# Start of the sample-attention steps in the short-convolution phase, placement of the branch-a results, and column order in the final norm

A Trainium2 kernel in Tile, reviewed for correctness before it was run.

## The reference

~~~python
import jax, jax.numpy as jnp
from jax import lax
import numpy as np
D_MODEL = 2048
BATCH = 1
SEQ = 256
DEPTH = 1
DEC_BATCH = 8
DEC_SEQ = 4
PAST_LEN = 2048
PAGE_SIZE = 128
HEAD_DIM = 128
HEADS_PER_GROUP = 4
GROUPS = ((128, 1), (512, 4), (2048, 16))
N_GROUPS = 3
N_ATT_HEADS = N_GROUPS * HEADS_PER_GROUP
ATT_WIDTH = N_ATT_HEADS * HEAD_DIM
ATT_OUT = HEADS_PER_GROUP * HEAD_DIM
BAND = 128
ATT_SCALE = HEAD_DIM ** -0.5
Q_BLOCK = 128
D_CONV = D_MODEL
CONV_W = 3
D_FF = 5632
LN_EPS = 1e-5
ALPHA = (2.0 * DEPTH) ** 0.25
BETA = (8.0 * DEPTH) ** -0.25
kernel_name = 'hybrid_shortconv_dilated_swa_convffn_step'
def _proj_sizes():
    return (D_CONV, D_CONV, D_CONV, ATT_WIDTH, ATT_WIDTH, ATT_WIDTH, D_MODEL, D_MODEL)
def _split_points():
    pts, acc = [], 0
    for s in _proj_sizes()[:-1]:
        acc += s
        pts.append(acc)
    return pts
def _layernorm(x, g, b):
    xf = x.astype(jnp.float32)
    mu = jnp.mean(xf, axis=-1, keepdims=True)
    var = jnp.mean(jnp.square(xf - mu), axis=-1, keepdims=True)
    return ((xf - mu) * lax.rsqrt(var + LN_EPS) * g.astype(jnp.float32) + b.astype(jnp.float32)).astype(x.dtype)
def _causal_dwconv(u, prev, w):
    t = u.shape[1]
    up = jnp.concatenate([prev.astype(u.dtype), u], axis=1)
    y = sum(w[i] * up[:, i:i + t] for i in range(CONV_W))
    return y.astype(u.dtype), up[:, t:]
def _alibi_slopes():
    h = jnp.arange(1, N_ATT_HEADS + 1, dtype=jnp.float32)
    return jnp.exp2(-8.0 * h / N_ATT_HEADS).reshape(N_GROUPS, HEADS_PER_GROUP)
def _dilated_band_prompt(q, k, v, slopes, dil):
    n, s, h, dh = q.shape
    u = s // dil
    nblk = -(-u // Q_BLOCK)
    upad = nblk * Q_BLOCK
    def classes(a, front):
        a = a.reshape(n, u, dil, h, dh).transpose(0, 2, 1, 3, 4)
        return jnp.pad(a, ((0, 0), (0, 0), (front, upad - u), (0, 0), (0, 0)))
    qb = classes(q, 0).reshape(n, dil, nblk, Q_BLOCK, h, dh)
    def windows(a):
        a = classes(a, Q_BLOCK).reshape(n, dil, nblk + 1, Q_BLOCK, h, dh)
        return jnp.concatenate([a[:, :, :-1], a[:, :, 1:]], axis=3)
    kw, vw = windows(k), windows(v)
    qi = jnp.arange(Q_BLOCK)[:, None]
    kj = jnp.arange(2 * Q_BLOCK)[None, :]
    du = Q_BLOCK + qi - kj
    uk = jnp.arange(nblk)[:, None, None] * Q_BLOCK + kj[None] - Q_BLOCK
    valid = (du >= 0) & (du <= BAND) & (uk >= 0)
    bias = slopes[:, None, None] * (dil * du).astype(jnp.float32)[None]
    sc = jnp.einsum('nrbqhd,nrbkhd->nrbhqk', qb, kw).astype(jnp.float32) * ATT_SCALE - bias
    sc = jnp.where(valid[None, None, :, None], sc, -jnp.inf)
    m = jnp.max(sc, axis=-1, keepdims=True)
    p = jnp.exp(sc - m)
    den = jnp.sum(p, axis=-1, keepdims=True)
    o = jnp.einsum('nrbhqk,nrbkhd->nrbqhd', p / den, vw.astype(jnp.float32))
    lse = jnp.swapaxes((m + jnp.log(den))[..., 0], 3, 4)
    def back(a):
        a = a.reshape((n, dil, upad) + a.shape[4:])[:, :, :u]
        a = jnp.swapaxes(a, 1, 2)
        return a.reshape((n, s) + a.shape[3:])
    return back(o), back(lse)
def _dilated_band_sample(q, k_all, v_all, slopes, dil):
    t = q.shape[1]
    l = k_all.shape[1] - t
    j = jnp.arange(BAND + 1)
    idx = l + jnp.arange(t)[:, None] - dil * j[None, :]
    valid = idx >= 0
    idx = jnp.maximum(idx, 0)
    kg = k_all[:, idx]
    vg = v_all[:, idx]
    sc = jnp.einsum('nthd,ntjhd->nhtj', q, kg).astype(jnp.float32) * ATT_SCALE \
        - slopes[:, None, None] * (dil * j).astype(jnp.float32)
    sc = jnp.where(valid, sc, -jnp.inf)
    m = jnp.max(sc, axis=-1, keepdims=True)
    p = jnp.exp(sc - m)
    den = jnp.sum(p, axis=-1, keepdims=True)
    o = jnp.einsum('nhtj,ntjhd->nthd', p / den, vg.astype(jnp.float32))
    lse = jnp.swapaxes((m + jnp.log(den))[..., 0], 1, 2)
    return o, lse
def _layer(x, conv_mix_prev, kv_prev, conv_ffn_prev, w_in, w_conv_mix, w_branch_a, w_branch_b, w_out,
           ln1_g, ln1_b, w_up, w_conv_ffn, w_down, ln2_g, ln2_b):
    n, t, _ = x.shape
    z = jnp.einsum('ntd,de->nte', x, w_in)
    h, gate_b, gate_c, q, k, v, g_a, g_b = jnp.split(z, _split_points(), axis=-1)
    ya, conv_mix_new = _causal_dwconv(gate_c * h, conv_mix_prev, w_conv_mix)
    ya = gate_b * ya
    shp = (n, t, N_GROUPS, HEADS_PER_GROUP, HEAD_DIM)
    q, k, v = q.reshape(shp), k.reshape(shp), v.reshape(shp)
    slopes = _alibi_slopes()
    outs, lses, kv_new = [], [], []
    for g, (win, dil) in enumerate(GROUPS):
        kg, vg = k[:, :, g], v[:, :, g]
        if kv_prev is None:
            o, l = _dilated_band_prompt(q[:, :, g], kg, vg, slopes[g], dil)
        else:
            kg = jnp.concatenate([kv_prev[g][:, :, 0].astype(x.dtype), kg], axis=1)
            vg = jnp.concatenate([kv_prev[g][:, :, 1].astype(x.dtype), vg], axis=1)
            o, l = _dilated_band_sample(q[:, :, g], kg, vg, slopes[g], dil)
        keep = min(win, kg.shape[1])
        kv_new.append(jnp.stack([kg[:, kg.shape[1] - keep:], vg[:, vg.shape[1] - keep:]], axis=2))
        outs.append(o)
        lses.append(l)
    wg = jax.nn.softmax(jnp.stack(lses), axis=0)
    yb = jnp.einsum('gnth,gnthd->nthd', wg, jnp.stack(outs)).reshape(n, t, ATT_OUT).astype(x.dtype)
    mixed = jax.nn.sigmoid(g_a) * (ya @ w_branch_a) + jax.nn.sigmoid(g_b) * (yb @ w_branch_b)
    x1 = _layernorm(ALPHA * x + mixed @ w_out, ln1_g, ln1_b)
    a, b = jnp.split(x1 @ w_up, 2, axis=-1)
    a, conv_ffn_new = _causal_dwconv(a, conv_ffn_prev, w_conv_ffn)
    y = _layernorm(ALPHA * x1 + (jax.nn.silu(a) * b) @ w_down, ln2_g, ln2_b)
    return y, conv_mix_new, kv_new, conv_ffn_new
def setup_inputs(seed: int = 0) -> dict:
    key = jax.random.key(seed)
    ks = jax.random.split(key, 24)
    f32 = jnp.float32
    def nrm(k, shape, scale):
        return jax.random.normal(k, shape, f32) * scale
    col_scale = jnp.concatenate([jnp.full((sz,), sc, f32) for sz, sc in
                                 zip(_proj_sizes(), (BETA, 1.0, 1.0, 1.0, 1.0, BETA, 1.0, 1.0))])
    w_in = nrm(ks[0], (D_MODEL, sum(_proj_sizes())), D_MODEL ** -0.5) * col_scale
    kv_shape = lambda win: (DEC_BATCH, min(win, PAST_LEN), 2, HEADS_PER_GROUP, HEAD_DIM)
    return {
        'x_prompt': nrm(ks[1], (BATCH, SEQ, D_MODEL), 1.0),
        'x_sample': nrm(ks[2], (DEC_BATCH, DEC_SEQ, D_MODEL), 1.0),
        'state_conv_mix': nrm(ks[3], (DEC_BATCH, CONV_W - 1, D_CONV), 1.0),
        'cache_kv0': nrm(ks[4], kv_shape(GROUPS[0][0]), 1.0),
        'cache_kv1': nrm(ks[5], kv_shape(GROUPS[1][0]), 1.0),
        'cache_kv2': nrm(ks[6], kv_shape(GROUPS[2][0]), 1.0),
        'state_conv_ffn': nrm(ks[7], (DEC_BATCH, CONV_W - 1, D_FF), 1.0),
        'w_in': w_in,
        'w_conv_mix': nrm(ks[8], (CONV_W, D_CONV), CONV_W ** -0.5),
        'w_branch_a': nrm(ks[9], (D_CONV, D_MODEL), BETA * D_CONV ** -0.5),
        'w_branch_b': nrm(ks[10], (ATT_OUT, D_MODEL), BETA * ATT_OUT ** -0.5),
        'w_out': nrm(ks[11], (D_MODEL, D_MODEL), BETA * D_MODEL ** -0.5),
        'ln1_g': 1.0 + nrm(ks[12], (D_MODEL,), 0.02),
        'ln1_b': nrm(ks[13], (D_MODEL,), 0.02),
        'w_up': nrm(ks[14], (D_MODEL, 2 * D_FF), BETA * D_MODEL ** -0.5),
        'w_conv_ffn': nrm(ks[15], (CONV_W, D_FF), CONV_W ** -0.5),
        'w_down': nrm(ks[16], (D_FF, D_MODEL), BETA * D_FF ** -0.5),
        'ln2_g': 1.0 + nrm(ks[17], (D_MODEL,), 0.02),
        'ln2_b': nrm(ks[18], (D_MODEL,), 0.02),
    }
def reference(x_prompt, x_sample, state_conv_mix, cache_kv0, cache_kv1, cache_kv2, state_conv_ffn,
              w_in, w_conv_mix, w_branch_a, w_branch_b, w_out, ln1_g, ln1_b,
              w_up, w_conv_ffn, w_down, ln2_g, ln2_b):
    weights = (w_in, w_conv_mix, w_branch_a, w_branch_b, w_out, ln1_g, ln1_b,
               w_up, w_conv_ffn, w_down, ln2_g, ln2_b)
    nb = x_prompt.shape[0]
    zeros_mix = jnp.zeros((nb, CONV_W - 1, D_CONV), x_prompt.dtype)
    zeros_ffn = jnp.zeros((nb, CONV_W - 1, D_FF), x_prompt.dtype)
    y_prompt, cm_p, kv_p, cf_p = _layer(x_prompt, zeros_mix, None, zeros_ffn, *weights)
    y_sample, cm_s, kv_s, cf_s = _layer(x_sample, state_conv_mix, (cache_kv0, cache_kv1, cache_kv2),
                                        state_conv_ffn, *weights)
    return (y_prompt, y_sample, cm_p, kv_p[0], kv_p[1], kv_p[2], cf_p,
            cm_s, kv_s[0], kv_s[1], kv_s[2], cf_s)
_drawn_inputs = setup_inputs
def setup_inputs(seed=0):
    import zlib
    import numpy as np
    out = dict(_drawn_inputs(seed))
    spreads = {}
    factors = {'ln1_g': 7.991, 'ln1_b': 7.592, 'ln2_g': 8.015, 'ln2_b': 8.047}
    for name, (base, spread) in spreads.items():
        noise = np.random.default_rng([zlib.crc32(name.encode()), seed]).standard_normal(out[name].shape)
        drawn = base * np.exp(spread * noise) if base else spread * noise
        out[name] = __import__('jax').numpy.asarray(drawn.astype(out[name].dtype))
    for name, factor in factors.items():
        out[name] = (out[name] * factor).astype(out[name].dtype)
    return out
~~~

## The kernel before

This version passed the check below.

Parts that the change does not touch are left out, as marked.

~~~python
import math
from contextlib import ExitStack
import numpy as np
import concourse.bass as bass
import concourse.tile as tile
from concourse import mybir
from concourse._compat import with_exitstack
F32 = mybir.dt.float32
F32R = mybir.dt.float32r
AF = mybir.ActivationFunctionType
ALU = mybir.AluOpType
AX = mybir.AxisListType
PSUM = bass.MemoryType.PSUM
P = 128
D = 2048
KD = D // P
SEQ = 256
NB, NT = 8, 4
NS = NB * NT
T = SEQ + NS
H = T // 2
HG = H + 1
HX = 2 * HG + 2
FF = 5632
KF = FF // P
HK = KD // 2
THIRDS = (16, 16, 12)
PARTS = (0, 0, 8), (0, 8, 8), (1, 0, 16), (2, 0, 12)
N_COPY, N_LONG = 44, 10
NG, NH = 3, 4
DIL = (1, 4, 16)
BAND = 128
SCALE = P**-0.5
EPS = 1e-5
ALPHA = 2.0**0.25
UW = SEQ + 2 + NB * (NT + 2)
YW = UW - 2
BIG = 1e30
SW = NG * P + NG * NS
NC = 4
NI = SEQ // NC
NW = P // NC
NQ = P // 32
MB = 1 + 2 + 2
SLOPE = [[float(np.float32(2.0 ** (-8.0 * (g * NH + j + 1) / (NG * NH)))) for j in range(NH)] for g in range(NG)]
C_ID = 0
C_SB = C_ID + P
C_BM = C_SB + SW
C_TM = C_BM + NB * NS
C_M0 = C_TM + NT
C_M1 = C_M0 + NG * P
C_W = C_M1 + NG * 2 * P
R_WCM = 0
R_WCF = R_WCM + KD * 3
R_LN = R_WCF + KF * 3
R_SM = R_LN + 4 * KD
R_SF = R_SM + KD * 2 * NB
R_W = R_SF + KF * 2 * NB
NB_QKV = 3 * NG * NH
N_CT = 18
N_REST = 48
N_PIECE = 2
N_WARM = 17
PACE = 12, 13
LATER = 3
N_MOVES = 7
SUM_R = 0, 1, 2, 3
SUM_ALL = 15, 4, 5, 6, 7, 12, 13, 14
AHEAD = 5
PLAIN = range(8, 12)
OUT_ORDER = (0, 2), (2, 1), (3, 2), (5, 2), (7, 3), (15, 1), (10, 2), (12, 2), (14, 1)
N_FILL = 3, 4
MEAN_HI, MEAN_LO, DEV_HI, DEV_LO = range(0, P, 32)
@with_exitstack
def layer_kernel(ctx: ExitStack, tc: tile.TileContext, ins, outs):
    nc = tc.nc
    pe, dve, act, pool, sp = nc.tensor, nc.vector, nc.scalar, nc.gpsimd, nc.sync
    big = ctx.enter_context(tc.tile_pool(name="big", bufs=1))
    wp = ctx.enter_context(tc.tile_pool(name="wp", bufs=3))
    wk = ctx.enter_context(tc.tile_pool(name="wk", bufs=2))
    ps = ctx.enter_context(tc.tile_pool(name="ps", bufs=5, space=PSUM))
    uid = [0]
    def nm(s):
        uid[0] += 1
        return f"{s}_{uid[0]}"
    def sb(pl, shape, tag, dt=F32, bufs=None):
        return pl.tile(shape, dt, tag=tag, name=nm(tag), bufs=bufs)
    def acc(half=H):
        return sb(ps, [P, half, 2], "acc")
    def h2(ap):
        return ap.rearrange("p (h a) -> p h a", h=2)
    def h3(ap):
        return ap.rearrange("p k (h a) -> p k h a", h=2)
    def t2(ap):
        return ap.rearrange("p (a h) -> p h a", h=2)
    def att(cols=512):
        return sb(ps, [P, cols], "att", bufs=2)
    def f32(ap):
        return ap.bitcast(F32)
    loads, to_copy = [0], [0]
    w_load = [None]
    steps_on = [False]
    no_sync = mybir.DependencyInfo(mybir.DependencyClass.NoSync, mybir.DependencyReason.DATA)
    def behind(i, after):
        tc.add_manual_dep(i.ins, after.ins.name, no_sync, reason="pace")
    copies = [(outs["o_rest"][n], ins["rest"][n]) for n in range(N_REST)]
    copies += [(outs["o_" + c][n], ins[c][n]) for n in range(N_CT) for c in ("ck", "cv")]
    def copy_rest(after):
        if copies:
            behind(sp.dma_start(*copies.pop()), after)
    w_split = []
    def half_block(st, k0, n):
        hi = sb(wp, [P, HK, P], "whi", F32R, bufs=4)
        lo = sb(wp, [P, HK, P], "wlo", F32R, bufs=4)
        w_split[:] = split(hi[:, :n, :], lo[:, :n, :], st[:, k0 : k0 + n, :])
        return hi, lo, n
    def weight_list():
        for b in range(3, NB_QKV + 3 * KD):
            yield ins["w_in"][b], KD
        for gate, w, nk in ((0, "w_a", KD), (KD, "w_b", NH)):
            for i in range(KD):
                yield ins["w_in"][NB_QKV + 3 * KD + gate + i], KD
                yield ins[w][i], nk
        for i in range(KD):
            yield ins["w_out"][i], KD
        f = 0
        for third, k0, nf in PARTS:
            for _ in range(2 * nf):
                yield ins["w_up"][f], KD
                f += 1
            n = THIRDS[third] * P
            wd = sum(THIRDS[:third]) * KD * P * P
            for _ in range(KD):
                block = ins["w_down"][wd : wd + n * P].rearrange("(p c) -> p c", p=P)
                yield block[:, k0 * P : (k0 + nf) * P], nf
                wd += n * P
    w_left = weight_list()
    def prepare():
        src, nk = next(w_left, (None, 0))
        if nk == 0:
            return
        st = sb(wp, [P, KD, P], "wst")
        src = src.rearrange("p (k c) -> p k c", c=P)
        loads[0] += 1
        for k0 in range(0, nk, HK if loads[0] == 1 else nk):
            k = slice(k0, k0 + (HK if loads[0] == 1 else nk))
            d = sp.dma_start(st[:, k, :], src[:, k])
        w_load[0] = d
        if loads[0] >= 20 and nk >= N_LONG:
            to_copy[0] += nk
            if to_copy[0] >= N_COPY:
                to_copy[0] -= N_COPY
                copy_rest(d)
        w_ready.append([half_block(st, k0, min(HK, nk - k0)) for k0 in range(0, nk, HK)])
    last_mm = [None]
    prompt = [None, 0]
    soon, some_time = [], []
    def some_moves(n):
        for _ in range(n):
            for todo in (soon, some_time):
                if todo:
                    todo.pop(0)()
                    break
    def prompt_step():
        some_moves(N_MOVES)
        if prompt[0]:
            prompt[1] -= 1
            if prompt[1] <= 0:
                prompt[1] = next(prompt[0], None)
                if prompt[1] is None:
                    prompt[0] = None
    def next_block():
        w = w_ready.pop(0)
        if not w_ready:
            prepare()
        return w
    def product(x):
        w = next_block()
        if steps_on[0]:
            next(steps, None)
        o = acc(x[0].shape[-1])
        mms(o, w, x)
        prompt_step()
        return o.rearrange("p a h -> p h a")
    def two_products(x, nk):
        w = [next_block() for _ in range(2)]
        o = [acc() for _ in range(2)]
        for of in (range(nk - 1), range(nk - 1, nk)):
            for n in range(2):
                mms(o[n], w[n], x, of)
        for t in o:
            yield t.rearrange("p a h -> p h a")
    def mms(out, w, x, of=range(KD)):
        nk = sum(n for _, _, n in w)
        k = 0
        for hi, lo, n in w:
            for c in range(n):
                if k not in of:
# ... lines 199 to 208 left out
    ones_p = sb(big, [P, P], "ones_p", F32R)
    pool.memset(f32(ones_d), 1.0 / D)
    pool.memset(f32(ones_p), 1.0 / P)
    zero = sb(wk, [P, T], "cy", F32R, bufs=2)
    dve.memset(f32(zero), 0.0)
    o = sb(ps, [P, T], "acc")
# ... lines 215 to 222 left out
    w_two_hi = sb(big, [P, 2, KD, P], "yal", F32R)
    w_two_lo = [sb(wk, [P, 2, HK, P], "cache", F32R, bufs=3) for _ in range(2)]
    w_in_two = ins["w_in"][0:2].rearrange("b p (k c) -> p b k c", c=P)
    w_one = sb(wp, [P, KD, P], "wst")
    w_one_hi, w_one_lo = ([sb(wp, [P, HK, P], n, F32R, bufs=4) for _ in range(2)] for n in ("whi", "wlo"))
    w_in_one = ins["w_in"][2].rearrange("p (k c) -> p k c", c=P)
    for k0 in range(0, KD, N_PIECE):
        k = slice(k0, k0 + N_PIECE)
        if k0 == N_PIECE:
            i_table = act.copy(sb(wk, [P, 2], "wgb", bufs=2), f32(zero[:, :2]))
        i_x = (act if k0 <= N_PIECE else sp).dma_start(xs[:, k], x_in[:, k])
        if k0 == N_PIECE:
# ... lines 235 to 305 left out
    o_squares = m_all[0]
    dd_all = sb(big, [P, KD * T], "dd")
    n = (2 + NC) * P
    late = dd_all[:, : n + MB * P].rearrange("p (b k) -> p b k", k=P)
    v_of = [v_two[0], v_two[1], v_two[0], late[:, : 2 + NC]]
    sT_of = [sT] * (NH - 1) + [late[:, 2 + NC :]]
    out_of = [(o_two, o_squares, oT)] * (NH - 1) + [(late[:, 0:2], late[:, 2:4], dd_all[:, 4 * P : 6 * P])]
    prm = sb(big, [P, R_W], "prm")
    ident = cst[:, C_ID : C_ID + P]
# ... lines 315 to 322 left out
    def load_distances():
        for h, c0 in ((0, C_M0), (1, C_M1)):
            nk = (1 + h) * P
            m = ins["cst"][:, c0 : c0 + NG * nk].rearrange("(i c) (g k) -> c i g k", c=NC, g=NG)
            for c in range(NC):
                at = slice(c * NW, (c + 1) * NW)
                behind(sp.dma_start(m_near[h][at], m[c, :, 0]), w_load[0])
                behind(sp.dma_start(m_all[h][at], m[c, :, 1:]), w_load[0])
        pool.memset(m_far[:, 0], BIG)
        pool.memset(s_all[:, 1, far_keys(0) :], 0.0)
        for h in range(2):
            for c in range(NC):
                at = slice(c * NW, (c + 1) * NW)
                pool.tensor_copy(
                    m_far[at, h, :, : (1 + h) * NW], m_all[h][at].rearrange("p g (i c) -> p c g i", c=NC)[:, c]
                )
# ... lines 339 to 346 left out
    def to_features(j):
        o_two, o_squares, oT = out_of[j]
        squares(o_squares, o_two)
        for c in range(NC):
            to = oT.rearrange("p (a h i c) -> p a c h i", a=2, h=2, c=NC // 2)[:, c % 2, c // 2]
            for d in range(0, P, 32):
                move(some_time, (c * 32, d), to[d : d + 32], o_squares[c * 32 : (c + 1) * 32, :, d : d + 32], True)
        some_time.append(lambda: split(h2(ybh[:, j])[:, :, :P], h2(ybl[:, j])[:, :, :P], h2(oT)))
    o_next = []
    def output_row():
# ... lines 357 to 374 left out
    def move(todo, quadrants, out, src, on_dve=False):
        if len(set(quadrants)) == 1:
            pool.tensor_copy(out, src)
        elif on_dve:
            todo.append(lambda: behind(dve.tensor_copy(out, src), w_split[1]))
# ... lines 380 to 391 left out
    def prompt_attention(j, q, kT, vT):
# ... lines 393 to 410 left out
        for h in range(2):
            near = (1 + h) * P
            for g in range(NG):
                out, by, src = (
                    far_part(s[h][:, near:], h, g), by_half(m_far[:, h, g - 1, : (1 + h) * NW]), far_part(s3[h][:, near:], h, g)
                ) if g else (s[h][:, :near], m_near[h], s3[h][:, :near])
                dve.scalar_tensor_tensor(out, by, -SLOPE[g][j] / SCALE, src, ALU.mult, ALU.add)
        sums = []
        for h in range(2):
            st = sb(wk, [P, 4], "st", bufs=4)
            dve.reduce_max(st[:, 0:1], s[h], AX.X)
            dve.tensor_scalar_mul(st[:, 1:2], st[:, 0:1], -SCALE)
# ... lines 423 to 441 left out
        o_next.append((j, v, sums))
    kv = dd_all[:, : 2 * 2 * NG * T].rearrange("p (b c g t) -> p b c g t", b=2, c=2, g=NG)
    sw = [dd_all[:, 2 * 2 * NG * T :], sb(wk, [P, (NB + 1) * NH * NS], "sw", bufs=1)]
    n_half = NH * NT * P // 2
    n = (2 + NC + MB) * P
    halves = [dd_all[:, n + h * n_half : n + (h + 1) * n_half] for h in range(2)]
    def far_tile(tile, w, sums, b):
        n = NH // 2
# ... lines 450 to 463 left out
    def weighted(part, on_act):
# ... lines 465 to 467 left out
        if on_act:
# ... lines 469 to 471 left out
            return
        behind(pool.tensor_tensor(o, t, w.unsqueeze(3).broadcast_to([P, *n]), ALU.mult), w_split[1])
    def folded(part):
        t, _, _, out = part
        behind(dve.tensor_reduce(
            out, t.rearrange("p (a b q c) -> p a b q c", a=out.shape[1], b=out.shape[2], c=32), AX.X, ALU.add,
            apply_transpose=True,
        ), w_split[1])
    def sample_steps():
# ... lines 481 to 518 left out
        def scores():
            dve.tensor_tensor(s[:, : NG * P], s[:, : NG * P], sbias[:, : NG * P], ALU.add)
            dve.tensor_tensor(s[:, NG * P :], ps_s[0], sbias[:, NG * P :], ALU.add)
            st = sb(wk, [P, 4], "st", bufs=4)
            dve.reduce_max(st[:, 0:1], s, AX.X)
            dve.tensor_scalar_mul(st[:, 1:2], st[:, 0:1], -SCALE)
# ... lines 525 to 537 left out
            for g in range(NG):
                row += four_parts(po, sums_v[g], start=g == 0, stop=False)
            for j in range(NH):
                at = slice(j * NS, (j + 1) * NS)
                row += [
                    pe.matmul(po[d : d + 32, at], vn[:, j, d : d + 32], sTn[:, at], start=False, stop=j == NH - 1)
                    for d in range(0, P, 32)
                ]
            in_a_row(row)
            split(*(h3(t)[:, :, :, P:] for t in (ybh, ybl)), po.rearrange("p (j a h) -> p j h a", j=NH, h=2))
        for i, o in enumerate(range(0, P, 32)):
            if i == 1:
                dve.tensor_tensor(sel, ident[:, :32], ident[:, 32:64], ALU.add)
            elif i:
                dve.tensor_tensor(sel, sel, ident[:, o : o + 32], ALU.add)
        todo = {}
        def at(n, what, *args):
            todo.setdefault(n, []).append((what, args))
        tiles = {}
        def load(which, n):
            tiles[which, n] = t = sb(wk, [P, 2048], "cache", bufs=3)
            behind(sp.dma_start(t, ins[which][n]), w_load[0])
        parts = {}
        def multiply(u, h, which, n, t):
            w, sums = (q_s, sums_k) if which == "ck" else (sT.rearrange("p g (j r) -> p g j r", j=NH), sums_v)
            if h:
                pass
            elif n < 2:
                parts[u] = list(near_tile(tiles[which, n], w[:, 0], sums[0], t, n * NB // 2))
            else:
                g, b = 1 + (n - 2) // NB, (n - 2) % NB
                parts[u] = list(far_tile(tiles[which, n], w[:, g], sums[g], b))
            weighted(parts[u][h], h == 1)
        def fold(u, h):
            folded(parts[u][h])
        near = [(n, t) for n in range(2) for t in range(NT)]
        far = [(n, 0) for n in range(2, N_CT)]
        u = 0
        now = LATER
        for which, order in (("ck", far + near), ("cv", near + far)):
            for i, (n, t) in enumerate(order):
                for h in range(2):
                    when = now + (2 * i + h) * PACE[0] // PACE[1]
                    if t == h == 0:
                        at(when - LATER, load, which, n)
                    at(when, multiply, u, h, which, n, t)
                    at(when + 1, fold, u, h)
                u += 1
            if which == "ck":
                for d, what in ((2, key_sums), (4, scores)):
                    at(when + d, what)
                for d, blocks in (
                    ((3, 3, 4, 4), scores_by_row), ((6, 6, 7, 7), weights_by_key), ((14, 15, 16), new_values),
                ):
                    what = by_fours(blocks)
                    for n in d:
                        at(when + n, what)
                now = when + 9
        at(when + 3, output)
        first = {load: 0, fold: 1, scores: 3}
        for n in range(when + 4):
            for what, args in sorted(todo.get(n, ()), key=lambda a: first.get(a[0], 2)):
                what(*args)
            yield
    steps = sample_steps()
    q_first = first_three()
    for j in range(NH):
        for g in range(NG):
            q = (q_first.pop(0) if q_first else product(x)).rearrange("p h a -> p (a h)")
            act.copy(
                q_all[:, j, g].rearrange("p (h c i) -> p h c i", h=2, c=NC),
                q[:, :SEQ].rearrange("p (h i c) -> p h c i", h=2, c=NC),
            )
            act.copy(q_s[:, g, j], q[:, SEQ:])
            if j == 1 and g == 1:
                load_distances()
            elif j == 1:
                for dst, src in ((prm, ins["prm"]),) if g else ((cst, ins["cst"][:, :C_BM]),):
                    behind(sp.dma_start(dst, src), w_load[0])
            steps_on[0] = j * NG + g >= NH * NG - 1 - LATER
    for j in range(NH):
        kT, vT = (kv[:, j % 2, c] for c in range(2))
        for g in range(NG):
            for t in (kT, vT):
                o = product(x)
                act.copy(t[:, g, :].rearrange("p (a h) -> p a h", h=2), o.rearrange("p h a -> p a h"))
                if t is kT and g:
                    act.copy(
                        k_class[:, g - 1].rearrange("p (b h) i -> p h b i", h=2),
                        o[:, :, :P].rearrange("p h (i b) -> p h b i", b=NC // 2),
                    )
        pool.tensor_copy(k_s[:, :, j, :], kT[:, :, SEQ:])
        pool.tensor_copy(v_s[:, j], vT[:, :, SEQ:])
        act.dma_start(outs["o_k"][j].rearrange("p (g t) -> p g t", g=NG), kT)
        act.dma_start(outs["o_v"][j].rearrange("p (g t) -> p g t", g=NG), vT)
        prompt[:] = [prompt_attention(j, q_all[:, j], kT, vT), 0]
        prompt_step()
    def conv_in(u, state):
        pool.memset(u[:, 0:2], 0.0)
        tail = u[:, SEQ + 2 :].rearrange("p (b r) -> p b r", b=NB)
        pool.tensor_copy(tail[:, :, 0:2], prm[:, state : state + 2 * NB].rearrange("p (b r) -> p b r", b=NB))
        return u[:, 2 : SEQ + 2], tail[:, :, 2:]
    def conv(u, w0):
        y = sb(wk, [P, YW], "cy", bufs=2)
        act.activation(y, u[:, :YW], AF.Copy, scale=prm[:, w0 : w0 + 1])
        for i in (1, 2):
            dve.scalar_tensor_tensor(y, u[:, i : i + YW], prm[:, w0 + i : w0 + i + 1], y, ALU.mult, ALU.add)
        return y
    def of_tokens(p, s):
        return t2(p), s.rearrange("p b (r h) -> p h b r", h=2)
    def of_halves(t):
        return t[:, :, :P], t[:, :, P:].rearrange("p h (b r) -> p h b r", b=NB)
    def last_rows(dst, u):
        pool.tensor_copy(dst[:, 0:2], u[:, SEQ : SEQ + 2])
        return pool.tensor_copy(
            dst[:, 2:].rearrange("p (b r) -> p b r", b=NB),
            u[:, SEQ + 2 :].rearrange("p (b r) -> p b r", b=NB)[:, :, NT:],
        )
    def gated(out, y, o, add=None):
        yt = y[:, SEQ : SEQ + NB * (NT + 2)].rearrange("p (b r) -> p b r", b=NB)
        for a, b, c in zip(of_halves(h2(out)), of_tokens(y[:, :SEQ], yt[:, :, 2:]), of_halves(o)):
            if add is None:
                dve.tensor_tensor(a, b, c, ALU.mult)
            elif len(a.shape) == 3:
                dve.scalar_tensor_tensor(a, c, add, b, ALU.add, ALU.mult)
            else:
                for h in range(2):
                    dve.scalar_tensor_tensor(a[:, h], c[:, h], add, b[:, h], ALU.add, ALU.mult)
    cm = sb(big, [P, KD, 2 + 2 * NB], "cm")
    for i in range(KD):
        ph = product(x)
        h = sb(wk, [P, T], "h", bufs=2)
        act.copy(h2(h), ph)
        pc = product(x)
        u = sb(wk, [P, UW + 2], "u", bufs=2)
        up, us = conv_in(u[:, :UW], R_SM + i * 2 * NB)
        for a, b, c in zip(of_tokens(up, us), of_halves(h2(h)), of_halves(pc)):
            dve.tensor_tensor(a, b, c, ALU.mult)
        last_rows(cm[:, i], u[:, :UW])
        y = conv(u, R_WCM + i * 3)
        pb = product(x)
        if i == 0:
            yah, yal = (sb(big, [P, KD, T], n, F32R) for n in ("yah", "yal"))
        ya = sb(wk, [P, T], "ya", bufs=2)
        gated(ya, y, pb)
        split(yah[:, i], yal[:, i], ya)
    sp.dma_start(outs["o_cm"].rearrange("p (k r) -> p k r", k=KD), cm)
    ma = dd_all.rearrange("p (k t) -> p k t", t=T)
    for i in range(KD):
        pg = product(x)
        sg = sb(wk, [P, T], "h", bufs=2)
        act.activation(h2(sg), pg, AF.Sigmoid)
        o = product((h3(yah), h3(yal)))
        dve.tensor_tensor(h2(ma[:, i]), h2(sg), o, ALU.mult)
    for _ in steps:
        pass
    steps_on[0] = False
    mxh = sb(big, [P, KD, T], "yah", F32R)
    mxl = sb(big, [P, KD, T], "yal", F32R)
    for i in range(KD):
        pg = product(x)
        sg = sb(wk, [P, T], "h", bufs=2)
        act.activation(h2(sg), pg, AF.Sigmoid)
        o = product((h3(ybh), h3(ybl)))
        m = sb(wk, [P, T], "ya", bufs=2)
        dve.tensor_tensor(h2(m), h2(sg), o, ALU.mult)
        pool.tensor_tensor(m, m, ma[:, i], ALU.add)
        split(mxh[:, i], mxl[:, i], m)
    dd = sb(big, [P, KD, T], "dd")
    lw = sb(wk, [P, 7, T], "cache", bufs=3)
    class Norm:
        def __init__(self, g, b, tail):
            self.g, self.b, self.tail = g, b, tail
            self.s1, self.s2, self.c = (lw[:, k] for k in range(3))
        def first(self, d):
            hi = sb(wk, [P, T], "ya", F32R, bufs=2)
            act.copy(hi, d)
            p = att(T)
            pe.matmul(p, ones_p, hi, start=True, stop=True)
            act.copy(h2(self.c) if self.tail else self.c, t2(p) if self.tail else p)
            dve.tensor_tensor(d, d, p, ALU.subtract)
        def add(self, i, d):
            last = i == KD - 1
            q = self.s2 if i == 0 else sb(wk, [P, T], "cy", bufs=2)
            act.activation(q, d, AF.Square)
            i_sum = None
            if i == 0:
                i_sum = pool.tensor_copy(self.s1, d)
            elif not last or not self.tail:
                pool.tensor_tensor(self.s1, self.s1, d, ALU.add)
                i_sum = pool.tensor_tensor(self.s2, self.s2, q, ALU.add)
            if i == KD - 2:
                act.activation(lw[:, 3, 0:1], q[:, 0:1], AF.Abs_reciprocal_sqrt)
            if i == KD - 1 - self.tail:
                self.w = w = sb(big, [P, 4, T], "ybl", F32R)
                split(w[:, 0:2], w[:, 2:4], lw[:, 0:2])
            if last:
                p = self.p1, self.p2 = att(T), att(T)
                row = [last_mm[0]]
                for k in range(4):
                    row.append(
                        pe.matmul(p[k % 2], ones_d, self.w[:, k], start=k < 2, stop=k >= 2 and not self.tail)
                    )
                if self.tail:
                    row += [pe.matmul(o, f32(ones_d), e, start=False, stop=True) for o, e in zip(p, (d, q))]
                in_a_row(row)
                last_mm[0] = row[-1]
            return i_sum
        def at(self, c, i):
            return prm[:, c + i : c + i + 1]
        def finish(self):
            mu, v, r, t = (lw[:, k] for k in range(3, 7))
            act.copy(mu, self.p1)
            act.activation(t, self.p1, AF.Square)
            dve.scalar_tensor_tensor(v, self.p2, EPS, t, ALU.add, ALU.subtract)
            act.activation(r, v, AF.Abs_reciprocal_sqrt)
            dve.tensor_tensor(t, r, r, ALU.mult)
            dve.scalar_tensor_tensor(t, t, -0.5, v, ALU.mult, ALU.mult)
            dve.scalar_tensor_tensor(r, t, 1.5, r, ALU.add, ALU.mult)
            dve.scalar_tensor_tensor(mu, mu, -1.0, r, ALU.mult, ALU.mult)
            self.r, self.nmr = r, mu
        def factors(self, w):
            g, b = (prm[:, c : c + KD] for c in (self.g, self.b))
            n = KD // 4
            for i in range(0, KD, n):
                k = slice(i, i + n)
                f = sb(wk, [P, n, P], "sw", F32R, bufs=1)
                pool.memset(f32(f), 0.0)
                act.activation(f[:, :, MEAN_HI], g[:, k], AF.Copy, scale=-1.0)
                act.activation(f[:, :, MEAN_LO], g[:, k], AF.Copy, scale=-1.0)
                dve.scalar_tensor_tensor(
                    f[:, :, MEAN_HI + 1], g[:, k], -1.0, f32(f[:, :, MEAN_HI]), ALU.mult, ALU.subtract
                )
                act.copy(f[:, :, DEV_HI], b[:, k])
                act.copy(f[:, :, DEV_LO], b[:, k])
                dve.tensor_tensor(f[:, :, DEV_HI + 1], b[:, k], f32(f[:, :, DEV_HI]), ALU.subtract)
                yield
                p = att(n * P).rearrange("p (k c) -> p k c", k=n)
                for _ in turned(p, f32(f)):
                    pass
                yield
                act.copy(w[:, k], p)
        def prepare(self, i, d, hi, lo):
            return act.activation(hi, d, AF.Copy, scale=self.at(self.g, i)), dve.scalar_tensor_tensor(
                lo, d, self.at(self.g, i), f32(hi), ALU.mult, ALU.subtract
            )
        def finish_out(self, dh, dl, d_plain, w, rows, d_last, g_last, y, out):
            mu, t, r = (lw[:, k] for k in range(2, 5))
            mean, v = self.p1, self.p2
            r0 = sb(ps, [P, T], "acc")
            in_act = [act.activation(t, mean, AF.Square), act.copy(mu, mean)]
            def lower(at, src):
                return dve.tensor_tensor(rows[at : at + 32], src[at : at + 32], f32(rows[at : at + 32]), ALU.subtract)
            in_act.append(act.copy(rows[: MEAN_LO + 32], mean[: MEAN_LO + 32]))
            in_dve = [dve.scalar_tensor_tensor(v, v, EPS, t, ALU.add, ALU.subtract)]
            in_dve.append(lower(MEAN_LO, mean))
            in_act.append(act.activation(r0, v, AF.Abs_reciprocal_sqrt))
            in_act.append(act.activation(t, r0, AF.Square))
            in_dve.append(dve.scalar_tensor_tensor(t, t, -0.5, v, ALU.mult, ALU.mult))
            in_dve.append(dve.scalar_tensor_tensor(r, t, 1.5, r0, ALU.add, ALU.mult))
            in_pe = [last_mm[0]]
            idle = sb(ps, [P, T], "long", bufs=1)
            def fill(n):
                in_pe.extend(pe.matmul(idle, ident_r, dh[:, 0], start=True, stop=True) for _ in range(n))
            def parts(i, o=None):
                o = sb(ps, [P, T], "acc") if o is None else o
                if i == KD - 1:
                    in_pe.append(pe.matmul(o, g_last, d_last, start=True, stop=False))
                else:
                    in_pe.append(pe.matmul(o, ident_r, dh[:, i], start=True, stop=False))
                    in_pe.append(pe.matmul(o, ident_r, dl[:, i], start=False, stop=False))
                return o
            def product_r(i, o):
                in_dve.append(dve.tensor_tensor(y[:, i], o, r, ALU.mult))
            early = [(i, parts(i)) for i in SUM_R]
            fill(N_FILL[0])
            in_pe += [pe.matmul(o, w[:, i], rows, start=False, stop=True) for i, o in early]
            dev = v
            in_dve.append(dve.tensor_tensor(dev, v, r, ALU.mult))
            in_act.append(act.copy(rows[DEV_HI:], dev[DEV_HI:]))
            for n, (i, o) in enumerate(early):
                if n == 2:
                    in_dve.append(lower(DEV_LO, dev))
                product_r(i, o)
            def complete(i, o):
                in_pe.append(pe.matmul(o, w[:, i], rows, start=False, stop=True))
                product_r(i, o)
            late = [(SUM_ALL[0], parts(SUM_ALL[0], att(T)))]
            fill(N_FILL[1])
            late.append((SUM_ALL[1], parts(SUM_ALL[1], sb(ps, [P, T], "long", bufs=1))))
            late.append((SUM_ALL[2], parts(SUM_ALL[2])))
            late += [(i, parts(i)) for i in SUM_ALL[3:AHEAD]]
            for o in late[: AHEAD - 1]:
                complete(*o)
            for n, i in enumerate(SUM_ALL[AHEAD:], AHEAD - 1):
                late.append((i, parts(i)))
                complete(*late[n])
            complete(*late[-1])
            in_pool, in_sp = [], []
            for b, op in ((mu, ALU.subtract), (r, ALU.mult)):
                for k0 in range(0, len(PLAIN), 2):
                    k = d_plain[:, k0 : k0 + 2]
                    in_pool.append(pool.tensor_tensor(k, k, b.unsqueeze(1).broadcast_to([P, 2, T]), op))
            for k0, n in OUT_ORDER:
                for i in range(k0, k0 + n):
# ... lines 843 to 853 left out
    for i in range(KD):
        o = product((h3(mxh), h3(mxl)))
        xf = sb(wk, [P, T], "h", bufs=2)
        pool.tensor_tensor(h2(xf), f32(x[0][:, i]), f32(x[1][:, i]), ALU.add)
        if i == 0:
            dve.scalar_tensor_tensor(h2(dd[:, i]), h2(xf), ALPHA, o, ALU.mult, ALU.add)
            n1.first(dd[:, i])
            for c in range(2):
                split(xh[:, :, c, H], xl[:, :, c, H], prm[:, R_LN + c * KD : R_LN + (c + 1) * KD])
        else:
            dve.scalar_tensor_tensor(xf, xf, ALPHA, n1.c, ALU.mult, ALU.subtract)
            dve.tensor_tensor(h2(dd[:, i]), h2(xf), o, ALU.add)
        act.activation(x[0][:, i], h2(dd[:, i]), AF.Copy, scale=n1.at(n1.g, i))
        dve.scalar_tensor_tensor(
            x[1][:, i], h2(dd[:, i]), n1.at(n1.g, i), f32(x[0][:, i]), ALU.mult, ALU.subtract
        )
        n1.add(i, dd[:, i])
    n1.finish()
    def normed(o):
        w = sb(wk, [P, 2], "wgb", bufs=2)
        act.copy(w, o[:, :, H])
        t = sb(wk, [P, T], "h", bufs=2)
        dve.tensor_tensor(h2(t), o[:, :, :H], h2(n1.r), ALU.mult)
        dve.scalar_tensor_tensor(t, n1.nmr, w[:, 0:1], t, ALU.mult, ALU.add)
        return h2(t), w[:, 1:2]
    cf = sb(big, [P, KF, 2 + 2 * NB], "qk_s")
    f = 0
    n2 = Norm(R_LN + 2 * KD, R_LN + 3 * KD, True)
    n2_w = sb(wk, [P, KD, P], "cache", F32R, bufs=3)
    factors = n2.factors(n2_w)
    ident_r = sb(big, [P, P], "v_s", F32R)
    act.copy(ident_r, ident)
    sums = []
    for part, (_, _, nf) in enumerate(PARTS):
        gh = sb(big, [P, KD, T], "yah", F32R)
        gl = sb(big, [P, KD, T], "yal", F32R)
        for k in range(nf):
            pa = product(x_gb if part == 0 else x)
            u = sb(wk, [P, UW + 2], "u", bufs=2)
            up, us = conv_in(u[:, :UW], R_SF + f * 2 * NB)
            if part == 0:
                pa, b1 = normed(pa)
                for a, b in zip(of_tokens(up, us), of_halves(pa)):
                    act.activation(a, b, AF.Identity, bias=b1)
            else:
                for a, b in zip(of_tokens(up, us), of_halves(pa)):
                    act.copy(a, b)
            i_rows = last_rows(cf[:, f], u[:, :UW])
            y = conv(u, R_WCF + f * 3)
            act.activation(y, y, AF.Silu)
            pb = product(x_gb if part == 0 else x)
            gf = sb(wk, [P, T], "ya", bufs=2)
            if part == 0:
                gated(gf, y, *normed(pb))
# ... lines 908 to 913 left out
            if part == 0:
                for i in range(k * KD // nf, (k + 1) * KD // nf):
                    with tc.issue_after(i_rows.ins):
                        pool.tensor_tensor(dd[:, i], dd[:, i], n1.r, ALU.mult)
                        pool.tensor_tensor(dd[:, i], dd[:, i], n1.nmr, ALU.add)
                    act.activation(dd[:, i], dd[:, i], AF.Identity, bias=n1.at(n1.b, i), scale=n1.at(n1.g, i))
        if f == KF:
            sp.dma_start(outs["o_cf"].rearrange("p (k r) -> p k r", k=KF), cf)
        if f == KF:
            dh, dl = (sb(big, [P, KD, T], n, F32R) for n in ("xh", "xl"))
            n2_rows = sb(big, [P, T], "ybh", F32R)
            pool.memset(f32(n2_rows[DEV_HI:]), 0.0)
            g_last = sb(wk, [P, P], "ya", bufs=2)
            act.activation(g_last, ident, AF.Copy, scale=n2.at(n2.g, KD - 1))
            d_plain = sb(wk, [P, len(PLAIN), T], "sw", bufs=1)
        first_two = two_products((h3(gh), h3(gl)), nf) if nf < N_LONG else ()
        for i in range(KD):
            o = next(first_two) if i < 2 and first_two else product((h3(gh), h3(gl)))
            if part == 0:
                for i_x, *before in zip(split(x[0][:, i], x[1][:, i], h2(dd[:, i])), last_split, w_split):
                    for b in before:
                        behind(i_x, b)
                dve.scalar_tensor_tensor(h2(dd[:, i]), h2(dd[:, i]), ALPHA, o, ALU.mult, ALU.add)
            elif f < KF:
                dve.tensor_tensor(h2(dd[:, i]), h2(dd[:, i]), o, ALU.add)
            else:
                if i > 0:
                    i_c = pool.tensor_tensor(dd[:, i], dd[:, i], n2.c, ALU.subtract)
                    if i > 2:
                        behind(i_c, sums[i - 3])
                by_sum = i not in PLAIN
                d = sb(wk, [P, T], "h", bufs=2) if by_sum else d_plain[:, i - PLAIN[0]]
                dve.tensor_tensor(
                    d.rearrange("p (a h) -> p a h", h=2), dd[:, i].rearrange("p (h a) -> p a h", h=2),
                    o.rearrange("p h a -> p a h"), ALU.add,
                )
                if i == 0:
                    n2.first(d)
                sums.append(n2.add(i, d))
                if by_sum and i < KD - 1:
                    n2.prepare(i, d, dh[:, i], dl[:, i])
# ... lines 955 to 1101 left out
def kernel(**inputs):
# ... lines 1103 to 1106 left out
    for name, a in _lay_out(inputs).items():
        a = np.ascontiguousarray(a)
        arrays[f"in_{name}"] = a
        ins[name] = nc.dram_tensor(f"in_{name}", a.shape, F32, kind="ExternalInput").ap()
    for name, shape in _shapes().items():
        outs[name] = nc.dram_tensor(f"out_{name}", shape, F32, kind="ExternalOutput").ap()
# ... lines 1113 to 1118 left out
~~~

## The change

The background steps of the sample attention pause for the first three products of the short-convolution phase, so that the last prompt-attention head does not compete with them there. They therefore end three products later, inside the branch-a loop. Branch-a results 12 and 13 move from the shared `dd_all` region to the two idle `u` buffers, so they no longer land on step scratch that may still be live. In the final layer norm, column block 4 is now summed before block 15.

~~~diff
--- before.py
+++ after.py
@@ -62,11 +62,12 @@
 N_PIECE = 2
 N_WARM = 17
 PACE = 12, 13
 LATER = 3
+APART = 12, 13
 N_MOVES = 7
 SUM_R = 0, 1, 2, 3
-SUM_ALL = 15, 4, 5, 6, 7, 12, 13, 14
+SUM_ALL = 4, 15, 5, 6, 7, 12, 13, 14
 AHEAD = 5
 PLAIN = range(8, 12)
 OUT_ORDER = (0, 2), (2, 1), (3, 2), (5, 2), (7, 3), (15, 1), (10, 2), (12, 2), (14, 1)
 N_FILL = 3, 4
@@ -664,8 +665,9 @@
                 for h in range(2):
                     dve.scalar_tensor_tensor(a[:, h], c[:, h], add, b[:, h], ALU.add, ALU.mult)
     cm = sb(big, [P, KD, 2 + 2 * NB], "cm")
     for i in range(KD):
+        steps_on[0] = i > 0
         ph = product(x)
         h = sb(wk, [P, T], "h", bufs=2)
         act.copy(h2(h), ph)
         pc = product(x)
@@ -681,15 +683,17 @@
         ya = sb(wk, [P, T], "ya", bufs=2)
         gated(ya, y, pb)
         split(yah[:, i], yal[:, i], ya)
     sp.dma_start(outs["o_cm"].rearrange("p (k r) -> p k r", k=KD), cm)
-    ma = dd_all.rearrange("p (k t) -> p k t", t=T)
+    ma = [dd_all[:, i * T : (i + 1) * T] for i in range(KD)]
     for i in range(KD):
+        if i in APART:
+            ma[i] = sb(wk, [P, UW + 2], "u", bufs=2)[:, :T]
         pg = product(x)
         sg = sb(wk, [P, T], "h", bufs=2)
         act.activation(h2(sg), pg, AF.Sigmoid)
         o = product((h3(yah), h3(yal)))
-        dve.tensor_tensor(h2(ma[:, i]), h2(sg), o, ALU.mult)
+        dve.tensor_tensor(h2(ma[i]), h2(sg), o, ALU.mult)
     for _ in steps:
         pass
     steps_on[0] = False
     mxh = sb(big, [P, KD, T], "yah", F32R)
@@ -700,9 +704,9 @@
         act.activation(h2(sg), pg, AF.Sigmoid)
         o = product((h3(ybh), h3(ybl)))
         m = sb(wk, [P, T], "ya", bufs=2)
         dve.tensor_tensor(h2(m), h2(sg), o, ALU.mult)
-        pool.tensor_tensor(m, m, ma[:, i], ALU.add)
+        pool.tensor_tensor(m, m, ma[i], ALU.add)
         split(mxh[:, i], mxl[:, i], m)
     dd = sb(big, [P, KD, T], "dd")
     lw = sb(wk, [P, 7, T], "cache", bufs=3)
     class Norm:
~~~

## The check

The check is the build for the chip, then a run in the instruction-level simulator with its race detector on. The run must end, and the outputs must be finite and agree with the reference within bounds. The ways it can end:

A. it passes
B. a data race: two accesses to the same memory (SBUF, PSUM or DRAM) that nothing orders, a PSUM bank conflict among them
C. a semaphore race: a wait that different increments can meet, or an increment or clear that is not ordered with a wait and can change what the wait sees
D. deadlock or hang: instructions wait on each other for ever, whether the build finds the cycle, the simulator stops, or the run times out
E. NaN or inf turns up in an output or on the way
F. wrong values: finite, but they differ from the reference by more than the check allows
G. a read of memory that was never written or still holds another tile's data, or an access out of bounds
H. the build refuses the kernel: no space, an operand or instruction that the hardware rules do not allow, or a check of the builder such as low-precision accumulation
I. the chip stops the program with an error

## The review, before the run

**Step schedule against `dd_all` (highest risk).** With `PACE` 12/13, the last `ck` multiply falls at n = 3 + 47*12//13 = 46. Then `now` = 55, the last `cv` multiply is at 98, its fold at 99, and `output` at 101.

- The q loop spends n = 0..2 and the kv loop n = 3..26.
- Before the change, the conv loop spent 27..74 and the branch-a loop began at 75.
- Now `steps_on[0] = i > 0` skips three products. Conv spends 27..71 and branch-a begins at 72.
- `output` therefore runs inside the second product of i = 14, after `ma[12]` and `ma[13]` are written and before `ma[14]` is.

`sw[0]` is `dd_all[:, 3456:4608]`, which is exactly blocks 12..15 of width 288. Blocks 12 and 13 now live elsewhere. Blocks 14 and 15 are written after every step has been emitted. Nothing in `sw[0]` can be overwritten early, whichever sums the hidden lines put there.

**`halves` and `late`.**
- `halves` covers columns 1408..3456, blocks 4 to 11. Only the near tiles can plausibly use it. Had far tiles used it, the old version would already have overwritten it.
- The near `cv` folds end at n = 55 + 13 + 1 = 69, which is conv product 45 of 0..47. They finish before any `ma` write.
- At the other end, near `ck` work starts at n = 32. That is now conv product 8 instead of 5, which leaves more room after the last head's `kT`/`vT`, whose memory `halves` shares.
- `late` belongs to the last prompt head, whose `prompt_attention` steps `prompt_step()` drives on every product. The pause does not touch those steps.

**The `u` slots.**
- `sb(wk, [P, UW + 2], "u", bufs=2)[:, :T]` has 308 columns and uses 288. Tag, size and buffer count are unchanged, so no space is added.
- Both slots are free once the last conv blocks are read. They are then held from i = 12, 13 until `pool.tensor_tensor(m, m, ma[i], ALU.add)` in the next loop.
- Between those points the visible code takes only `h` and `ya` from `wk`. The feed-forward `u` tiles come later, so there is no slot cycle.
- The multiply writes all 288 columns through `h2(ma[i])`, and the add reads the same 288. No unwritten byte is read. The plain slices of `dd_all` name the same columns as the old rearranged view.

**Slots whose old tile could outlive the new one.** `yah`/`yal` are first written after the third conv product, and steps 27..29 now follow that write. They are ordinary `ck` loads and far `ck` multiplies and folds; the multiplies and folds are the same kind as step 30, which already followed it. The three `cache` buffers merely hold their data for longer.

**End of steps.** n = 102 and 103 only exhaust the generator, and `for _ in steps: pass` still precedes every read of `ybh`/`ybl` by the next loop.

**Final norm.**
- `SUM_ALL` holds the same eight blocks. Block 4 takes the `att` tile and block 15 takes `long`.
- The `att` tile needs the slot of `mean`, whose readers are all emitted earlier.
- The second `long` tile is first written after the last `fill`, as before.
- `parts` chooses the fp32 `g_last`/`d_last` path by `i == KD - 1`, not by list position.
- The Trainium skill, "PSUM — Partial Sum Buffer", says a starting matmul clears the written bits of a whole bank. Each sum here has its own padded bank, so swapping two of them is harmless.
- The `acc` demand (`r0`, four early, then rotation) does not change. `y[:, 4]` is ready earlier for the output pair (3, 2), and 15 is still ready before its place in `OUT_ORDER`.

**Numerics.** The operations and operand precisions are the same. Only placement and order move.

**Least trust:** the margin at i = 14. `output` is emitted one product before `ma[14]` overwrites `sw[0]`, so one more skipped product would need block 14 apart too. The count closes as written.

A 0.93, B 0.01, C 0.005, D 0.02, E 0.005, F 0.02, G 0.005, H 0.004, I 0.001.

Forecast: A.

## The result

The version passed the check. It also gave the right result on a Trainium2 chip.

## An earlier try

An earlier version of this change gave wrong values:

~~~text
output 0 (1, 256, 2048): relative error 6.618e-07 (under 2e-2 is asked for); farthest at (0, 17, 15): -5.543515205383301 for -5.543540000915527
output 1 (8, 4, 2048): relative error 2.175e-01 (under 2e-2 is asked for); farthest at (3, 1, 662): 5.7505669593811035 for -1.9477458000183105
output 2 (1, 2, 2048): relative error 6.356e-07 (under 2e-2 is asked for); farthest at (0, 1, 516): -0.684683084487915 for -0.6846856474876404
output 3 (1, 128, 2, 4, 128): relative error 4.394e-07 (under 2e-2 is asked for); farthest at (0, 24, 0, 0, 125): -4.823162078857422 for -4.823165416717529
output 4 (1, 256, 2, 4, 128): relative error 4.438e-07 (under 2e-2 is asked for); farthest at (0, 43, 0, 0, 105): 1.8249807357788086 for 1.824977993965149
output 5 (1, 256, 2, 4, 128): relative error 4.431e-07 (under 2e-2 is asked for); farthest at (0, 83, 0, 0, 88): -0.23488537967205048 for -0.23488843441009521
output 6 (1, 2, 5632): relative error 4.737e-07 (under 2e-2 is asked for); farthest at (0, 0, 5298): 10.350152015686035 for 10.350166320800781
output 7 (8, 2, 2048): relative error 6.275e-07 (under 2e-2 is asked for); farthest at (1, 0, 2009): -1.696061611175537 for -1.6960653066635132
[cut]
~~~

From that version to this one:

~~~diff
--- before.py
+++ after.py
@@ -57,18 +57,19 @@
 R_SF = R_SM + KD * 2 * NB
 R_W = R_SF + KF * 2 * NB
 NB_QKV = 3 * NG * NH
 N_CT = 18
 N_REST = 48
 N_PIECE = 2
 N_WARM = 17
 PACE = 12, 13
 LATER = 3
+APART = 12, 13
 N_MOVES = 7
 SUM_R = 0, 1, 2, 3
 SUM_ALL = 4, 15, 5, 6, 7, 12, 13, 14
 AHEAD = 5
 PLAIN = range(8, 12)
 OUT_ORDER = (0, 2), (2, 1), (3, 2), (5, 2), (7, 3), (15, 1), (10, 2), (12, 2), (14, 1)
 N_FILL = 3, 4
 MEAN_HI, MEAN_LO, DEV_HI, DEV_LO = range(0, P, 32)
 @with_exitstack
@@ -677,38 +678,40 @@
         last_rows(cm[:, i], u[:, :UW])
         y = conv(u, R_WCM + i * 3)
         pb = product(x)
         if i == 0:
             yah, yal = (sb(big, [P, KD, T], n, F32R) for n in ("yah", "yal"))
         ya = sb(wk, [P, T], "ya", bufs=2)
         gated(ya, y, pb)
         split(yah[:, i], yal[:, i], ya)
     sp.dma_start(outs["o_cm"].rearrange("p (k r) -> p k r", k=KD), cm)
-    ma = dd_all.rearrange("p (k t) -> p k t", t=T)
+    ma = [dd_all[:, i * T : (i + 1) * T] for i in range(KD)]
     for i in range(KD):
+        if i in APART:
+            ma[i] = sb(wk, [P, UW + 2], "u", bufs=2)[:, :T]
         pg = product(x)
         sg = sb(wk, [P, T], "h", bufs=2)
         act.activation(h2(sg), pg, AF.Sigmoid)
         o = product((h3(yah), h3(yal)))
-        dve.tensor_tensor(h2(ma[:, i]), h2(sg), o, ALU.mult)
+        dve.tensor_tensor(h2(ma[i]), h2(sg), o, ALU.mult)
     for _ in steps:
         pass
     steps_on[0] = False
     mxh = sb(big, [P, KD, T], "yah", F32R)
     mxl = sb(big, [P, KD, T], "yal", F32R)
     for i in range(KD):
         pg = product(x)
         sg = sb(wk, [P, T], "h", bufs=2)
         act.activation(h2(sg), pg, AF.Sigmoid)
         o = product((h3(ybh), h3(ybl)))
         m = sb(wk, [P, T], "ya", bufs=2)
         dve.tensor_tensor(h2(m), h2(sg), o, ALU.mult)
-        pool.tensor_tensor(m, m, ma[:, i], ALU.add)
+        pool.tensor_tensor(m, m, ma[i], ALU.add)
         split(mxh[:, i], mxl[:, i], m)
     dd = sb(big, [P, KD, T], "dd")
     lw = sb(wk, [P, 7, T], "cache", bufs=3)
     class Norm:
         def __init__(self, g, b, tail):
             self.g, self.b, self.tail = g, b, tail
             self.s1, self.s2, self.c = (lw[:, k] for k in range(3))
         def first(self, d):
             hi = sb(wk, [P, T], "ya", F32R, bufs=2)
~~~

## Which parts matter

Each of these was run through the same check:

- the change without its part at lines 668 to 668 (from `ph = product(x)`) of the kernel before: passed the check
- the change without its part at lines 685 to 687 (from `ma = dd_all.rearrange("p (k t) -> p k t", t=T)`) of the kernel before: was refused by the build ("AssertionError: tensor_tensor partition size mismatch: AP[0] has 16 partitions, AP[1] has 128 partitions /   line 1116, in kernel: layer_kernel(tc, ins, outs) /   line 693, in layer_kernel: dve.tensor_tensor(h2(ma[i]), h2(sg), o, ALU.mult)")

## Why

**Blocks 12 and 13.** This is the riskiest place, and the earlier try decides it. That try already had the new `SUM_ALL`, and its only difference from this version is the `APART` part. It gave a relative error of 2.175e-01 in output 1 (`y_sample`) while output 0 (`y_prompt`) was right to 6.618e-07.

The step count explains it:
- The last `cv` multiply is at n = 55 + 47*12//13 = 98, its fold at 99 and `output` at 101.
- `steps_on[0] = i > 0` postpones the remaining steps by three products, so trip i of the branch-a loop runs steps 72 + 2i and 73 + 2i.
- `ma[12]` is therefore written after step 97 and `ma[13]` after step 99.
- Before the change those writes came after step 100 and after `output`, so only `ma[12]` preceded `output`, and that version passed.

`sw[0]` is `dd_all[:, 3456:4608]`, which is blocks 12 to 15. In the earlier try the branch-a results entered that region while steps remained. Tile orders accesses to the same bytes as the code emits them, so this is an ordered overwrite that gives wrong values, not a race.

The intact prompt output points to the direction. A block of `ma` holds 256 prompt columns and 32 sample columns. Step data written over `ma` would most likely have spoiled prompt rows as well. The likely fault is `ma` written over sample data that a later step still read.

**Blocks 14 and 15.** `output` runs in the second product of i = 14, because 73 + 28 = 101. The line `dve.tensor_tensor(h2(ma[i]), h2(sg), o, ALU.mult)` follows that product. The two blocks can stay in `dd_all`.

**The `u` slots.** The last conv trips release both slots. `ma[12]` and `ma[13]` then hold them until `pool.tensor_tensor(m, m, ma[i], ALU.add)`. The next `u` tile visible in the code belongs to the feed-forward part. The shape `[P, UW + 2]` (308 columns) is kept, so the tag does not grow, and the 288 columns read are all written.

A third index in `APART` would put three tiles on `bufs=2`. Its first write, in the branch-a loop, would wait for a slot released only by an add in the loop after it. Not run.

**The list form of `ma`.** Without lines 685 to 687 the build refuses: "AP[0] has 16 partitions, AP[1] has 128 partitions". On the old rearranged view, `ma[i]` indexes the partition dimension and leaves the 16 blocks in front. That run shows that the list and the new index belong together. It says nothing about placement.

**The pause.** Without line 668 the change passed, so the pause is not needed for correct values. It is what makes the separate placement necessary. `for _ in steps: pass` still stands before the products of the next loop that read `ybh` and `ybl`.

**The norm order.** `parts` picks the `g_last` path by `i == KD - 1`, not by position in the list, so swapping 4 and 15 changes which PSUM tile each uses and the order of the two sums, not the operands of either. The earlier try had this order with output 0 right.

**Not settled.** The use of `sw[0]` is in omitted lines. Whether block 12, block 13 or both did the damage is open, and so is whether `output` reads blocks 14 or 15. The farthest error lay in batch 3. That does not decide it without the layout. The pause and `SUM_ALL` may serve speed, but no timing is shown.

## On a chip

The version also gave the right result on a Trainium2 chip; this rests on the result as stated. Whether the pause and the new order save time is not shown.

## The review in hindsight

The forecast was right, and the deciding step was the count: "Conv spends 27..71 and branch-a begins at 72", set against `sw[0]` as "exactly blocks 12..15 of width 288". From it came the statement that `output` runs "after `ma[12]` and `ma[13]` are written and before `ma[14]` is". Those are the two blocks whose separate placement divides the failing earlier try from this version.

The checks on `halves` also hold by recount. The near `cv` folds end at step 69, which is conv product 45, before any `ma` write.

One statement went further than the code shown. The review wrote that "one more skipped product would need block 14 apart too". With one more skipped product `ma[14]` would be written after step 100, so the claim presumes that `output` still uses block 14, and the lines that would show this are omitted. The old schedule is a warning here: it wrote `ma[12]` after step 100 and before `output` at 101, and it passed. Being inside `sw[0]` before the last step is therefore not by itself proof of damage. The review gave the old start of the branch-a loop as 75 but did not carry the count on to this comparison.

## What to carry to other kernels

When background work emitted step by step is paused or delayed, recount the last step against every foreground write into memory it borrows. In the earlier try, three postponed steps let at least one result block land in scratch that was most likely still in use. Ordered reuse of one region through views can produce wrong values with no race to report, so check the step count and compare with the reference. When a view becomes a list of slices, change every index with it, because the same subscript on the view selects partitions.
